# Earlier prefetch of the accumulated partial outputs, and a different spare buffer for the gate ring, in the paired branch products

A Trainium2 kernel in Tile, reviewed for correctness before it was run.

## The reference

~~~python
import math
import jax, jax.numpy as jnp
from jax import lax
import numpy as np
D_MODEL = 1024
BATCH = 1
SEQ = 1024
DEPTH = 1
RWKV_HEADS = 8
RWKV_HD = 64
RWKV_W = RWKV_HEADS * RWKV_HD
DECAY_LORA = 64
ICLR_LORA = 64
VRES_LORA = 32
GATE_LORA = 128
LNX_EPS = 64e-5
SB_HEADS = 8
SB_HD = 64
SB_W = SB_HEADS * SB_HD
SB_BLOCK = 128
MEM_LEN = 256
MEM_HEADS = 4
MEM_HD = 128
MEM_W = MEM_HEADS * MEM_HD
N_BRANCH = 3
BRANCH_W = 512
D_FF = 2816
CONV_W = 3
NORM_EPS = 1e-6
RWKV_SPLITS = (RWKV_W, RWKV_W, RWKV_W, DECAY_LORA, ICLR_LORA, GATE_LORA)
RWKV_COLS = sum(RWKV_SPLITS)
IN_COLS = RWKV_COLS + 3 * SB_W + MEM_W + N_BRANCH * D_MODEL
kernel_name = "hybrid_rwkv7_stickbreak_memxattn_convffn"
def rms_norm(x, g, eps=NORM_EPS):
    xf = x.astype(jnp.float32)
    y = xf * lax.rsqrt(jnp.mean(xf * xf, axis=-1, keepdims=True) + eps)
    return (y * g.astype(jnp.float32)).astype(x.dtype)
def split_heads(t, h, d):
    return t.reshape(t.shape[:-1] + (h, d))
def token_shift(p, mu):
    prev = jnp.pad(p, ((0, 0), (1, 0), (0, 0)))[:, :-1]
    return p + (prev - p) * mu
def rwkv7_recurrence(r, decay, k, v, kk, a):
    b, t, h, n = r.shape
    xs = tuple(jnp.moveaxis(z, 1, 0) for z in (r, decay, k, v, kk, a))
    def step(S, inp):
        r_t, w_t, k_t, v_t, kk_t, a_t = inp
        sa = jnp.einsum('bhij,bhj->bhi', S, -kk_t)
        S = (S * w_t[:, :, None, :]
             + sa[..., None] * (kk_t * a_t)[:, :, None, :]
             + v_t[..., None] * k_t[:, :, None, :])
        y_t = jnp.einsum('bhij,bhj->bhi', S, r_t)
        return S, y_t
    S0 = jnp.zeros((b, h, n, n), jnp.float32)
    _, ys = lax.scan(step, S0, xs)
    return jnp.moveaxis(ys, 0, 1)
def rwkv7_branch(p, mu, w0, w2, a0, a2, g2, k_k, k_a, r_k, lnx_g, lnx_b, v_first, vres):
    dt = p.dtype
    p = token_shift(p, mu)
    idx = list(np.cumsum(RWKV_SPLITS)[:-1])
    r, k, v, wl, al, gl = jnp.split(p, idx, axis=-1)
    f32 = jnp.float32
    w = -jax.nn.softplus(-(w0 + jnp.tanh(wl) @ w2).astype(f32)) - 0.5
    decay = jnp.exp(-jnp.exp(w))
    a = jax.nn.sigmoid((a0 + al @ a2).astype(f32))
    g = jax.nn.sigmoid(gl) @ g2
    if vres is None:
        v_first = v
    else:
        v0, v1, v2 = vres
        v = v + (v_first - v) * jax.nn.sigmoid(v0 + (v @ v1) @ v2)
    kk = split_heads((k * k_k).astype(f32), RWKV_HEADS, RWKV_HD)
    kk = kk / jnp.maximum(jnp.sqrt(jnp.sum(kk * kk, axis=-1, keepdims=True)), 1e-12)
    k = k.astype(f32) * (1.0 + (a - 1.0) * k_a.astype(f32))
    rh = split_heads(r.astype(f32), RWKV_HEADS, RWKV_HD)
    kh = split_heads(k, RWKV_HEADS, RWKV_HD)
    vh = split_heads(v.astype(f32), RWKV_HEADS, RWKV_HD)
    ah = split_heads(a, RWKV_HEADS, RWKV_HD)
    dh = split_heads(decay, RWKV_HEADS, RWKV_HD)
    y = rwkv7_recurrence(rh, dh, kh, vh, kk, ah)
    mean = jnp.mean(y, axis=-1, keepdims=True)
    var = jnp.mean(jnp.square(y - mean), axis=-1, keepdims=True)
    y = (y - mean) * lax.rsqrt(var + LNX_EPS)
    y = y.reshape(y.shape[:2] + (RWKV_W,)) * lnx_g.astype(f32) + lnx_b.astype(f32)
    bonus = jnp.sum(rh * kh * r_k.astype(f32), axis=-1, keepdims=True) * vh
    y = (y + bonus.reshape(y.shape)) * g.astype(f32)
    return y.astype(dt), v_first
def stick_breaking_attention(q, k, v):
    t_len = q.shape[2]
    scale = SB_HD ** -0.5
    outs = []
    for blk in range(t_len // SB_BLOCK):
        start = blk * SB_BLOCK
        end = start + SB_BLOCK
        qb = q[:, :, start:end]
        kb = k[:, :, :end]
        vb = v[:, :, :end]
        z = jnp.einsum('bhqd,bhkd->bhqk', qb, kb).astype(jnp.float32) * scale
        t_idx = start + jnp.arange(SB_BLOCK)
        s_idx = jnp.arange(end)
        mask = s_idx[None, :] < t_idx[:, None]
        log_1mb = jnp.where(mask, jax.nn.log_sigmoid(-z), 0.0)
        log_between = lax.cumsum(log_1mb, axis=3, reverse=True) - log_1mb
        attn = jnp.where(mask, jnp.exp(jax.nn.log_sigmoid(z) + log_between), 0.0)
        outs.append(jnp.einsum('bhqk,bhkd->bhqd', attn.astype(v.dtype), vb))
    return jnp.concatenate(outs, axis=2)
def stick_breaking_branch(p, q_g, k_g):
    b, t, _ = p.shape
    q, k, v = jnp.split(p, 3, axis=-1)
    q = rms_norm(split_heads(q, SB_HEADS, SB_HD), q_g).transpose(0, 2, 1, 3)
    k = rms_norm(split_heads(k, SB_HEADS, SB_HD), k_g).transpose(0, 2, 1, 3)
    v = split_heads(v, SB_HEADS, SB_HD).transpose(0, 2, 1, 3)
    o = stick_breaking_attention(q, k, v)
    return o.transpose(0, 2, 1, 3).reshape(b, t, SB_W)
def memory_branch(q, mem, mem_g, w_kv, q_g, k_g):
    b, t, _ = q.shape
    kv = rms_norm(mem, mem_g) @ w_kv
    mk, mv = jnp.split(kv, 2, axis=-1)
    qh = rms_norm(split_heads(q, MEM_HEADS, MEM_HD), q_g)
    kh = rms_norm(split_heads(mk, MEM_HEADS, MEM_HD), k_g)
    vh = split_heads(mv, MEM_HEADS, MEM_HD)
    s = jnp.einsum('bthd,bmhd->bhtm', qh, kh).astype(jnp.float32) * (MEM_HD ** -0.5)
    pr = jax.nn.softmax(s, axis=-1).astype(vh.dtype)
    o = jnp.einsum('bhtm,bmhd->bthd', pr, vh)
    return o.reshape(b, t, MEM_W)
def conv_ffn(x, g, w_up, conv_w, conv_b, w_down):
    h = rms_norm(x, g) @ w_up
    t = h.shape[1]
    hp = jnp.pad(h, ((0, 0), (CONV_W - 1, 0), (0, 0)))
    acc = conv_b + hp[:, 0:t] * conv_w[0]
    for i in range(1, CONV_W):
        acc = acc + hp[:, i:i + t] * conv_w[i]
    gate, val = jnp.split(acc, 2, axis=-1)
    return (jax.nn.silu(gate) * val) @ w_down
def setup_inputs(seed: int = 0) -> dict:
    key = jax.random.key(seed)
    ks = jax.random.split(key, 40)
    f32 = jnp.float32
    nrm = lambda k, s, sc: jax.random.normal(k, s, f32) * sc
    gain = lambda k, s: 1.0 + 0.05 * jax.random.normal(k, s, f32)
    L = DEPTH
    return {
        "x": nrm(ks[0], (BATCH, SEQ, D_MODEL), 1.0),
        "mem": nrm(ks[1], (BATCH, MEM_LEN, D_MODEL), 1.0),
        "norm1_g": gain(ks[2], (L, D_MODEL)),
        "w_in": nrm(ks[3], (L, D_MODEL, IN_COLS), D_MODEL ** -0.5),
        "shift_mu": jax.random.uniform(ks[4], (L, RWKV_COLS), f32, 0.0, 1.0),
        "decay_w0": jax.random.uniform(ks[5], (L, RWKV_W), f32, -6.0, 1.0),
        "decay_w2": nrm(ks[6], (L, DECAY_LORA, RWKV_W), 0.5 * DECAY_LORA ** -0.5),
        "iclr_a0": nrm(ks[7], (L, RWKV_W), 0.1),
        "iclr_a2": nrm(ks[8], (L, ICLR_LORA, RWKV_W), ICLR_LORA ** -0.5),
        "gate_g2": nrm(ks[9], (L, GATE_LORA, RWKV_W), GATE_LORA ** -0.5),
        "k_k": 0.85 + 0.05 * jax.random.normal(ks[10], (L, RWKV_W), f32),
        "k_a": gain(ks[11], (L, RWKV_W)),
        "r_k": nrm(ks[12], (L, RWKV_HEADS, RWKV_HD), 0.1),
        "lnx_g": gain(ks[13], (L, RWKV_W)),
        "lnx_b": nrm(ks[14], (L, RWKV_W), 0.02),
        "vres_v0": 1.0 + 0.1 * jax.random.normal(ks[15], (L - 1, RWKV_W), f32),
        "vres_v1": nrm(ks[16], (L - 1, RWKV_W, VRES_LORA), RWKV_W ** -0.5),
        "vres_v2": nrm(ks[17], (L - 1, VRES_LORA, RWKV_W), VRES_LORA ** -0.5),
        "sb_q_norm_g": gain(ks[18], (L, SB_HD)),
        "sb_k_norm_g": gain(ks[19], (L, SB_HD)),
        "mem_norm_g": gain(ks[20], (L, D_MODEL)),
        "w_mem_kv": nrm(ks[21], (L, D_MODEL, 2 * MEM_W), D_MODEL ** -0.5),
        "mem_q_norm_g": gain(ks[22], (L, MEM_HD)),
        "mem_k_norm_g": gain(ks[23], (L, MEM_HD)),
        "w_branch": nrm(ks[24], (L, N_BRANCH, BRANCH_W, D_MODEL), BRANCH_W ** -0.5),
        "w_out": nrm(ks[25], (L, D_MODEL, D_MODEL), D_MODEL ** -0.5),
        "norm2_g": gain(ks[26], (L, D_MODEL)),
        "w_up": nrm(ks[27], (L, D_MODEL, 2 * D_FF), D_MODEL ** -0.5),
        "conv_w": nrm(ks[28], (L, CONV_W, 2 * D_FF), CONV_W ** -0.5),
        "conv_b": nrm(ks[29], (L, 2 * D_FF), 0.02),
        "w_down": nrm(ks[30], (L, D_FF, D_MODEL), D_FF ** -0.5),
    }
def reference(x, mem, norm1_g, w_in, shift_mu, decay_w0, decay_w2, iclr_a0, iclr_a2, gate_g2,
              k_k, k_a, r_k, lnx_g, lnx_b, vres_v0, vres_v1, vres_v2, sb_q_norm_g, sb_k_norm_g,
              mem_norm_g, w_mem_kv, mem_q_norm_g, mem_k_norm_g, w_branch, w_out, norm2_g,
              w_up, conv_w, conv_b, w_down):
    b, t, _ = x.shape
    cut = [RWKV_COLS, RWKV_COLS + 3 * SB_W, RWKV_COLS + 3 * SB_W + MEM_W]
    v_first = None
    for l in range(DEPTH):
        h = rms_norm(x, norm1_g[l])
        proj = h @ w_in[l]
        p_rwkv, p_sb, q_mem, gate_logits = jnp.split(proj, cut, axis=-1)
        vres = None if l == 0 else (vres_v0[l - 1], vres_v1[l - 1], vres_v2[l - 1])
        y_a, v_first = rwkv7_branch(p_rwkv, shift_mu[l], decay_w0[l], decay_w2[l], iclr_a0[l],
                                    iclr_a2[l], gate_g2[l], k_k[l], k_a[l], r_k[l], lnx_g[l],
                                    lnx_b[l], v_first, vres)
        y_b = stick_breaking_branch(p_sb, sb_q_norm_g[l], sb_k_norm_g[l])
        y_m = memory_branch(q_mem, mem, mem_norm_g[l], w_mem_kv[l], mem_q_norm_g[l], mem_k_norm_g[l])
        ys = jnp.stack([y_a, y_b.astype(y_a.dtype), y_m.astype(y_a.dtype)], axis=2)
        branch_out = jnp.einsum('btnc,ncd->btnd', ys, w_branch[l])
        gates = jax.nn.sigmoid(gate_logits.reshape(b, t, N_BRANCH, D_MODEL))
        merged = jnp.sum(gates * branch_out, axis=2)
        x = x + merged @ w_out[l]
        x = x + conv_ffn(x, norm2_g[l], w_up[l], conv_w[l], conv_b[l], w_down[l])
    return x
_drawn_inputs = setup_inputs
def setup_inputs(seed=0):
    import zlib
    import numpy as np
    out = dict(_drawn_inputs(seed))
    spreads = {}
    factors = {'decay_w2': 8.0,
     'iclr_a0': 5.247,
     'k_k': 29.008,
     'k_a': 3.461,
     'lnx_g': 17.291,
     'lnx_b': 45.823,
     'sb_q_norm_g': 21.871,
     'sb_k_norm_g': 20.494,
     'mem_norm_g': 8.0,
     'mem_q_norm_g': 8.0,
     'mem_k_norm_g': 8.0,
     'conv_b': 14.842,
     'norm2_g': 5.777}
    for name, (base, spread) in spreads.items():
        noise = np.random.default_rng([zlib.crc32(name.encode()), seed]).standard_normal(out[name].shape)
        drawn = base * np.exp(spread * noise) if base else spread * noise
        out[name] = __import__('jax').numpy.asarray(drawn.astype(out[name].dtype))
    for name, factor in factors.items():
        out[name] = (out[name] * factor).astype(out[name].dtype)
    return out
~~~

## The kernel before

This version passed the check below.

Parts that the change does not touch are left out, as marked.

~~~python
import functools
import itertools
import math
from contextlib import ExitStack
import numpy as np
import concourse.bass as bass
import concourse.tile as tile
from concourse import mybir
from concourse._compat import with_exitstack
F32 = mybir.dt.float32
F32R = mybir.dt.float32r
BF16 = mybir.dt.bfloat16
AF = mybir.ActivationFunctionType
ALU = mybir.AluOpType
AX = mybir.AxisListType
T = 1024
D = 1024
C = 64
NC = T // C
NG = NC // 2
FF = 2816
NF = FF // 128
MEM = 256
SBD = 64
OFF = 19.4
EXPM = math.exp(-0.5)
PCOLS = {}
# ... lines 28 to 35 left out
NPAR = _n
KON = {}
# ... lines 38 to 41 left out
NKON = _n
class Trunk:
# ... lines 44 to 52 left out
    def t4(self, tag="w4", dt=F32, n=1024):
        pool = self.pool_a if tag in ("A", "it") else self.pool_w
        return pool.tile([128, n], dt, name=self.nm(tag), tag=tag, bufs=self.bufs_w[tag])
    def xt(self, name, dt=F32R):
        return self.pool_x.tile([128, 1024], dt, name=self.nm(name), tag="xt", bufs=16)
    def ps(self, tag="g"):
        return self.pool_ps.tile([128, 512], F32, name=self.nm(tag), tag=tag, bufs=self.bufs_p[tag])
    def small(self, tag, shape, dt=F32, bufs=2):
        return self.pool_s.tile(shape, dt, name=self.nm(tag), tag=tag, bufs=bufs)
# ... lines 62 to 64 left out
    def load_w(self, src, after=None):
        raw = self.pool_wt.tile([128, 1024], F32, name=self.nm("wr"), tag="wr", bufs=2)
# ... lines 67 to 84 left out
    def split_w(self, src):
        raw = self.load_w(src)
        hi = self.pool_wt.tile([128, 1024], F32R, name=self.nm("wh"), tag="wh", bufs=2)
        lo = self.pool_wt.tile([128, 1024], F32R, name=self.nm("wl"), tag="wl", bufs=2)
# ... lines 89 to 110 left out
    def behind(self, ins, prev):
        if prev is not None:
            self.tc.add_manual_dep(
# ... lines 114 to 120 left out
    def setup(self):
        nc, tc = self.nc, self.tc
        E = self.ctx.enter_context
        self.pool_c = E(tc.tile_pool(name="const", bufs=1))
        self.bufs_p = {"mm": 4, "g": 4}
        self.pool_ps = E(tc.tile_pool(name="psum", bufs=4, space=bass.MemoryType.PSUM))
        self.pool_d = E(tc.tile_pool(name="dram", bufs=1, space=bass.MemoryType.DRAM))
        self.pool_wt = E(tc.tile_pool(name="weights", bufs=2))
        self.pool_s = E(tc.tile_pool(name="small", bufs=2))
        self.kon = self.pool_c.tile([128, NKON], F32, name="kon")
        self.params = self.pool_c.tile([128, NPAR], F32, name="params")
# ... lines 132 to 137 left out
        self.scr = self.pool_d.tile([4, NG, 128, 1024], F32, name="scr")
        self.mad = self.pool_d.tile([128, 64, 64], F32, name="mad")
        self.vd = self.pool_d.tile([2, 2, NG, 64, 4, 64], F32, name="vd")
        self.td = self.pool_d.tile([2, NG, 2, 64, 2, 128], F32, name="td")
        self.yd = self.pool_d.tile([3, 4, 128, 1024], F32, name="yd")
        self.mrd = self.pool_d.tile([8, 128, 1024], F32, name="mrd")
        self.gsd = self.pool_d.tile([3, 8, 128, 1024], F32, name="gsd")
        self.x2d = self.pool_d.tile([8, 128, 1024], F32, name="x2d")
        self.vmd = self.pool_d.tile([128, 1024], F32, name="vmd")
        self.vsd = self.pool_d.tile([T + 1, 512], F32, name="vsd")
        self.actd = self.pool_d.tile([NF // 2, 7, 128, 512], F32, name="actd")
        self.ggd = self.pool_d.tile([4, 2, 128, 1024], F32, name="ggd")
    def consts(self):
        nc = self.nc
        self.half = self.pool_c.tile([128, 16], F32, name="half")
        nc.vector.memset(self.half, -0.5)
        self.offs = self.pool_c.tile([128, 2], F32, name="offs")
        nc.vector.memset(self.offs[:, 0:1], OFF)
        nc.vector.memset(self.offs[:, 1:2], -OFF)
        self.omm = self.pool_c.tile([128, 14], F32, name="omm")
        nc.vector.tensor_scalar(self.omm, self.par("mu", 0, 14), -1.0, 1.0, ALU.mult, ALU.add)
        self.omka = self.pool_c.tile([128, 4], F32, name="omka")
# ... lines 160 to 167 left out
    def startup(self):
# ... lines 169 to 184 left out
        def load_w(eng):
            raw = self.pool_wt.tile([128, 1024], F32, name=self.nm("wr"), tag="wr", bufs=2)
# ... lines 187 to 191 left out
        def split(i):
            if i < 2:
                hi, lo = (self.pool_wt.tile([128, 1024], F32R, name=self.nm(n), tag=n, bufs=2) for n in ("wh", "wl"))
# ... lines 195 to 277 left out
    def row_norm(self, sq):
# ... lines 279 to 283 left out
        self.rsc = self.pool_c.tile([128, 8], F32, name="rsc")
        self.rsqrt(self.rsc, pst[:, :8], 8, 1.0 / D, 1e-6)
        self.rscn = self.pool_c.tile([128, 8], F32, name="rscn")
        nc.vector.tensor_scalar(self.rscn, self.rsc, -1.0, None, ALU.mult)
        self.rsc2 = self.pool_c.tile([128, 32], F32, name="rsc2")[:, :8]
        nc.vector.tensor_tensor(self.rsc2, self.rsc, self.rsc, ALU.mult)
        self.rbc = self.pool_x.tile([128, 1024], F32, name="rbc", tag="rbc", bufs=1)
# ... lines 291 to 363 left out
    def rwkv_prep(self, p, krv, need):
# ... lines 365 to 383 left out
        P = self.t4("qk")
# ... lines 385 to 521 left out
    def inverse(self):
        nc = self.nc
        X = self.inst
# ... lines 525 to 540 left out
    def stage2(self):
# ... lines 542 to 548 left out
        A, Y, W, S = (slice(o, o + 64) for o in range(0, 256, 64))
# ... lines 550 to 808 left out
    def sb_qk(self, p, out):
# ... lines 810 to 827 left out
        def k_split(i):
            kr = st["k"][1]
            K, KL = st["K"]
# ... lines 831 to 843 left out
        def q_split(i):
            qr = st["q"][1]
            st.setdefault("S", []).append(self.t4("qk", F32R))
            S = st["S"][i]
# ... lines 848 to 861 left out
    def sb_attn(self, qk, need):
# ... lines 863 to 865 left out
        def front(u):
# ... lines 867 to 869 left out
            W = (b + 1) * 128
# ... lines 871 to 880 left out
        def weigh(u):
            W = (units[u][3] + 1) * 128
            sn = st[u]
            self.pinned(nc.vector.tensor_tensor_scan(sn[:, :W][:, ::-1], sn[:, :W][:, ::-1], self.smask[:, 1024 - W :][:, ::-1], 1.0, ALU.mult, ALU.max))
        def mid(u):
            b = units[u][3]
            W = (b + 1) * 128
# ... lines 888 to 1056 left out
            qhi, qlo = self.t4("qk", F32R), self.t4("qk", F32R)
            for i in range(2):
                hs = slice(i * 512, (i + 1) * 512)
                self.pinned(nc.scalar.activation(qhi[:, hs], pp[i], AF.Copy, scale=self.par("memq")))
                self.leave(self.pinned(nc.scalar.activation(sq[:, hs], pp[i], AF.Square)))
                self.pinned(nc.vector.scalar_tensor_tensor(qlo[:, hs], pp[i], self.par("memq"), qhi[:, hs].bitcast(F32), ALU.mult, ALU.subtract))
            st.extend((sq, qhi, qlo))
        def ss():
            sq, qhi, qlo = st
            pst = self.ps("g")
            for j in range(8):
                self.colsum(pst[:, j : j + 1], sq[:, j * 128 : (j + 1) * 128], self.ones[:, 0:1])
            out.extend((qhi, qlo, self.head_norm(pst, 1, 128, 128 ** -0.5)))
        return self.proj_item(self.I["w_in"][26 + h], fin, hook), ss
    def mem_attn(self, mq, need):
        nc = self.nc
        units = [(h, i) for h in range(4) for i in range(2)]
        es = {}
        def front(v):
            h, i = units[v]
            need(f"mq{h}")
            qhi, qlo, f = mq[h]
            e = self.t4("at")
            sm = self.small("sm", [128, 4])
            for b2 in range(2):
                pz = self.ps("g")
                for u in range(2):
                    bs = slice((i * 4 + b2 * 2 + u) * 128, (i * 4 + b2 * 2 + u + 1) * 128)
                    self.mm3([pz[:, u * 256 : (u + 1) * 256]], [qhi[:, bs], qlo[:, bs]],
                             [[kx[:, h * 256 : (h + 1) * 256]] for kx in self.kx], True, True)
                mxt = self.small("mxt", [128, 2])
                self.pinned(nc.vector.tensor_reduce(mxt, pz.rearrange("p (u m) -> p u m", u=2), AX.X, ALU.max))
                fs = slice(i * 4 + b2 * 2, i * 4 + b2 * 2 + 2)
                nb = self.small("nb", [128, 2])
                self.pinned(nc.vector.scalar_tensor_tensor(nb, mxt, -1.0, f[:, fs], ALU.mult, ALU.mult))
                for u in range(2):
                    o = (b2 * 2 + u) * 256
                    self.pinned(nc.scalar.activation(
                        e[:, o : o + 256], pz[:, u * 256 : (u + 1) * 256], AF.Exp, bias=nb[:, u : u + 1],
                        scale=f[:, fs.start + u : fs.start + u + 1], accum_out=sm[:, b2 * 2 + u : b2 * 2 + u + 1]))
            rc = self.small("rc", [128, 4])
            self.pinned(nc.vector.reciprocal(rc, sm))
            for b in range(4):
                self.pinned(nc.vector.tensor_scalar(e[:, b * 256 : (b + 1) * 256], e[:, b * 256 : (b + 1) * 256], rc[:, b : b + 1], None, ALU.mult))
            es[v] = e
        def mid(v):
            e, pT = es[v], self.t4("at")
            for j in range(2):
                pt = self.ps("g")
                for b in range(4):
                    self.transpose(pt[:, b * 128 : (b + 1) * 128], e[:, b * 256 + j * 128 : b * 256 + (j + 1) * 128])
                self.pinned(nc.scalar.activation(pT[:, j * 512 : (j + 1) * 512], pt, AF.Copy))
            es[v] = pT
        def back(v):
            h, i = units[v]
            pT = es.pop(v)
            y = pT[:, 0:512]
            py = self.ps("mm")
            for j in range(2):
                self.mmul(py, self.vm[:, j * 512 + h * 128 : j * 512 + (h + 1) * 128], pT[:, j * 512 : (j + 1) * 512], start=(j == 0), stop=(j == 1))
            self.pinned(nc.scalar.activation(y, py, AF.Copy))
            nc.scalar.dma_start(self.yd[2, h, :, i * 512 : (i + 1) * 512], y)
        for s in range(len(units) + 4):
            if s >= 4:
                back(s - 4)
            if s < len(units):
                front(s)
            yield
            if 2 <= s < len(units) + 2:
                mid(s - 2)
            yield
    def branch_mm(self, d, w, y, out, k):
        ks = slice(k * 256 + (d % 2) * 128, k * 256 + (d % 2) * 128 + 128)
        self.mm3(out, [a[:, ks] for a in w], [[y[k][i][:, h * 512 : (h + 1) * 512] for h in range(2)] for i in range(2)], k == 0, k == 3)
    def branch_pairs(self):
        nc = self.nc
        act = lambda *a, **k: self.pinned(nc.scalar.activation(*a, **k))
        vec = lambda o, a, b, op: self.pinned(nc.vector.tensor_tensor(o, a, b, op))
        gps = lambda o, a, b, op: self.pinned(nc.gpsimd.tensor_tensor(o, a, b, op))
        f = lambda x: x.bitcast(F32)
        two = lambda x: x.rearrange("p (k t) -> p k t", k=2)
        flat = lambda x: x.rearrange("p k t -> p (k t)")
        N, L, R = 8, slice(0, 512), slice(512, 1024)
        seq = [(0, 1)]
        for n in range(N):
            seq += [(n, 6), (n, 2), (n, 5), (n, 7), (n, 4)] + ([(n + 1, 1)] if n + 1 < N else []) + [(n, 3)]
        at = {x: s for s, x in enumerate(seq)}
        st, Y, W, S, G, bank, wh, wl, raws, early, ring, later = {}, {}, {}, {}, {}, {}, [], [], {}, [], [], []
        def load_y(b, tiles):
            raws[b] = [two(t) for t in tiles]
            for q, (k, t) in zip(raws[b], ((0, L), (0, R), (2, L), (2, R))):
                nc.sync.dma_start(f(q), self.yd[b, k : k + 2, :, t].rearrange("k p t -> p k t"))
        def load_first():
            load_y(1, [self.t4("A", dt) for dt in (F32, F32, F32, F32R)])
        def operands(b):
            q11, q12, q21, q22 = raws[b]
            if b == 1:
                st["big"] = self.pool_a.tile([128, 4, 1024], F32R, name="yhi", tag="inst")
            big = [two(st["big"][:, j]) for j in range(4)]
            new = lambda dt=F32R: two(early.pop(0) if early else self.xt("y", dt))
            low = lambda: two(self.t4("A", F32R)) if b == 1 else new()
            sub = lambda o, x, y: vec(o, x, y, ALU.subtract)
            def split(i, q, hi, lo):
                act(hi, f(q), AF.Copy)
                sub(lo, f(q), f(hi))
                Y[b, i] = hi, lo
            yield split(1, q11, big[0], big[1])
            yield sub(q11, q12, q11)
            yield split(2, q21, big[2], big[3])
            t2 = st["t2"] = new(F32)
            sub(t2, f(q22), q11)
            yield sub(q21, t2, q21)
            yield split(6, t2, new(), new())
            yield split(5, q11, new(), new())
            yield sub(q12, f(q22), q12)
            yield split(7, q12, new(), low())
            hi4, hi22 = new(), new()
            yield split(4, q21, hi4, low())
            yield split(3, q22, hi22, q22)
        def tiles(*dts):
            early.extend(self.xt("y", dt) for dt in dts)
        def begin():
            st["y"] = operands(1)
            next(st["y"])
        def load_w(n):
            if n < N:
                W[n] = self.load_w(self.I["w_br"][1 + n // 4, n % 4])
        def quads(n):
            w = W[n].rearrange("p (a k m c) -> p m a k c", a=2, k=2, m=2)
            return w[:, 0, 0], w[:, 0, 1], w[:, 1, 0], w[:, 1, 1]
        def weight_sums(n):
            if n < N:
                a11, a12, a21, a22 = quads(n)
                s1, s2 = S[n] = [st["s"][:, n % 2 * 512 + o : n % 2 * 512 + o + 256].rearrange("p (k c) -> p k c", k=2) for o in (0, 256)]
                gps(s1, a21, a22, ALU.add)
                gps(s2, s1, a11, ALU.subtract)
                gps(a21, a11, a21, ALU.subtract)
        def operand(s, tile, k=None):
            x = tile[s % 8 // 4][:, s % 4 * 256 : s % 4 * 256 + 256]
            return x.rearrange("p (k c) -> p k c", k=2) if k is None else x[:, k * 128 : (k + 1) * 128]
        def weight(s):
            if s >= len(seq):
                return
            n, i = seq[s]
            a11, a12, a21, a22 = quads(n)
            src = {1: a11, 2: a12, 3: S[n][1], 4: a22, 5: S[n][0], 6: S[n][1], 7: a21}[i]
            hi, lo = operand(s, wh), operand(s, wl)
            act(hi, src, AF.Copy)
            gps(lo, src, f(hi), ALU.subtract)
            if i == 6:
                gps(src, a12, src, ALU.subtract)
        def room():
            wh.append(self.pool_wt.tile([128, 1024], F32R, name=self.nm("wh"), tag="wh", bufs=2))
            wl.append(self.pool_wt.tile([128, 1024], F32R, name=self.nm("wl"), tag="wl", bufs=2))
        def w_first():
            room()
            load_w(0)
        def w_next():
            load_w(1)
        def gate(n, r):
            if n < N:
                g = G[n, r] = ring[(n % 2) * 2 + 1 - r]
                nc.sync.dma_start(g, self.gsd[1 + n // 4, n % 4 * 2 + r])
        def old(j):
            if j < 16:
                n, r = j // 2, 1 - j % 2
                nc.sync.dma_start(st["o"][j % 3], self.mrd[n % 4 * 2 + r])
        def put(n, r):
            nc.gpsimd.dma_start(self.mrd[n % 4 * 2 + r], G.pop((n, r)))
            if (n, r) == (2, 0):
                ring[3] = flat(st["t2"])
            gate(n + 2, r)
            if n > 3:
                old(n * 2 + 4 - r)
        def add(n, r):
            if n > 3:
                g = G[n, r]
                for h in (L, R):
                    vec(g[:, h], g[:, h], st["o"][(n * 2 + 1 - r) % 3][:, h], ALU.add)
            later.append([3, n, r])
        def product(s):
            n, i = seq[s]
            key, first = {1: ("A", True), 2: ("A", False), 6: ("B", True), 7: ("B", False), 5: ("C", True), 3: ("C", False), 4: ("D", True)}[i]
            if first:
                bank[n, key] = self.ps("mm")
            o, y = bank[n, key], Y[1 + n // 4, i]
            for k in range(2):
                for pi, (u, v) in enumerate(((0, 0), (0, 1), (1, 0))):
                    self.mmul(o, operand(s, (wh, wl)[u], k), y[v][:, k], start=(first and k == 0 and pi == 0),
                              stop=(k == 1 and pi == 2), skip_group_check=not first)
            p1 = st["t"][0][:, L] if n % 2 else st["t"][1][:, L]
            x2, x3 = st["t"][0][:, R], st["t"][1][:, R]
            if i == 1:
                act(p1, o, AF.Copy)
            elif i == 6:
                vec(x2, o, p1, ALU.add)
            elif i == 5:
                g = G[n, 0]
                vec(g[:, L], bank.pop((n, "A")), g[:, L], ALU.mult)
            elif i == 7:
                vec(p1, o, p1, ALU.add)
                vec(x3, bank[n, "C"], p1, ALU.add)
            elif i == 4:
                vec(p1, p1, o, ALU.subtract)
                g = G[n, 1]
                vec(g[:, L], p1, g[:, L], ALU.mult)
                vec(g[:, R], x3, g[:, R], ALU.mult)
                add(n, 1)
            elif i == 3:
                vec(x2, o, x2, ALU.add)
                g = G[n, 0]
                vec(g[:, R], x2, g[:, R], ALU.mult)
                add(n, 0)
        def run():
            yield
            ring.extend(self.t4() for _ in range(2))
            gate(0, 1)
            gate(0, 0)
            room()
            st["t"] = [self.pool_x.tile([128, 1024], F32, name=self.nm("rbc"), tag="rbc", bufs=1), st["x"]]
            for s in range(4, 7):
                weight(s)
            for s in range(len(seq)):
                product(s)
                n, i = seq[s]
                weight(s + 7)
                if s == 0:
                    self.close_gates()
                    ring.append(self.t4())
                    gate(1, 1)
                if s % 7 == 1:
                    load_w(s // 7 + 2)
                if s % 7 == 5:
                    weight_sums(s // 7 + 2)
                if s in (0, 2):
                    next(st["y"])
                if s == 1:
                    ring.append(flat(raws[1][2]))
                    gate(1, 0)
                for x in later:
                    x[0] -= 1
                while later and not later[0][0]:
                    put(*later.pop(0)[1:])
                if s == 1:
                    load_y(2, [self.xt("q", dt) for dt in (F32, F32, F32, F32R)])
                elif s == 20:
                    st["y"] = operands(2)
                elif 21 <= s <= 31 and s != 27:
                    next(st["y"])
                if s == 31:
                    st["o"] = [flat(x) for x in raws[2][:3]]
                    for j in (8, 9, 10):
                        old(j)
                yield
            for x in later:
                put(*x[1:])
        def sums_first():
            st["x"], st["s"] = self.xt("t", F32), self.xt("s", F32)
            weight_sums(0)
        step = lambda: next(st["y"])
        weights = lambda *ss: lambda: [weight(s) for s in ss]
        hook = lambda *fs: lambda: [g() for g in fs]
        hooks1 = {1: begin, 3: step, 5: step}
        hooks2 = {0: hook(w_first, lambda: tiles(F32, F32R)), 1: hook(step, w_next, lambda: tiles(F32R, F32R)), 2: hook(step, lambda: tiles(F32R, F32R)),
                  3: hook(step, lambda: tiles(F32R, F32R)), 4: sums_first, 5: hook(step, weights(0, 1)), 6: hook(step, weights(2, 3)), 7: lambda: weight_sums(1)}
        return load_first, hooks1, hooks2, run()
    def load_wo(self, k):
        slots = ["qk"] * 4 + ["at"] * 4 + ["it", "sp"] + ["qk"] * 4 + ["at"] * 2
        hl = [self.pool_l.tile([128, 1024], F32R, name="wo_sp", tag="sp", bufs=1) if s == "sp" else self.t4(s, F32R) for s in slots[2 * k : 2 * k + 2]]
        self.wo.append(self.split_raw(self.load_w(self.I["w_out"][k], self.last_go if k > 3 else None), *hl, k > 3))
    def branch_last(self):
        nc = self.nc
        self.wo = []
        y = self.yhl
        self.pin = True
        mg = lambda name, shape: self.pool_l.tile(shape, F32R, name=name, tag="l4")
        self.mg0 = [[mg(f"mg0_{i}_{k}", [128, 2, 512]) for k in range(4)] for i in range(2)]
        self.mg1 = [[[mg(f"mg1_{i}_{t}_{k}", [128, 4, 256]) for k in range(2)] for t in range(2)] for i in range(2)]
        rest = []
        go = {}
        def load(d):
            if d < 8:
                go[d] = self.t4("at"), self.t4()
                nc.sync.dma_start(go[d][0], self.gsd[0, d])
                self.last_go = nc.sync.dma_start(go[d][1], self.mrd[d])
        load(0)
        for d in range(8):
            if d % 2 == 0:
                w = self.split_w(self.I["w_br"][0, d // 2])
            load(d + 1)
            g, o = go.pop(d)
            pp = [self.ps("mm"), self.ps("mm")]
            if d == 0:
                for h in range(2):
                    for i, (a, b) in enumerate(((0, 0), (1, 0), (0, 1))):
                        for k in range(4):
                            self.mmul(pp[h], w[a][:, k * 256 : k * 256 + 128], y[k][b][:, h * 512 : (h + 1) * 512],
                                      start=(i == 0 and k == 0), stop=(i == 2 and k == 3))
            else:
                for k in range(4):
                    self.branch_mm(d, w, y, pp, k)
            if d in (1, 2, 3, 4):
                self.load_wo(d - 1)
            for h in range(2):
                hs = slice(h * 512, (h + 1) * 512)
                self.pinned(nc.vector.tensor_tensor(g[:, hs], pp[h], g[:, hs], ALU.mult))
            while rest:
                rest.pop(0)()
            for h in range(2):
                hs = slice(h * 512, (h + 1) * 512)
                self.pinned(nc.vector.tensor_tensor(g[:, hs], g[:, hs], o[:, hs], ALU.add))
                if h == 0:
                    parts = [[self.mg0[i][d // 2][:, d % 2] for i in range(2)] + [slice(0, 512)]]
                else:
                    parts = [[self.mg1[i][t][d // 4][:, d % 4] for i in range(2)] + [slice(512 + 256 * t, 768 + 256 * t)] for t in range(2)]
                for hi, lo, ts in parts:
                    nc.scalar.activation(hi, g[:, ts], AF.Copy)
                    rest.append(lambda lo=lo, x=g[:, ts], hi=hi: self.pinned(nc.vector.tensor_tensor(lo, x, hi.bitcast(F32), ALU.subtract)))
        while rest:
            rest.pop(0)()
        self.pin = False
    def out_proj(self):
        nc = self.nc
        for k in range(4, 8):
            self.load_wo(k)
        wo = self.wo
        raw0 = self.pool_a.tile([128, 8, 512], F32, name="raw0", tag="inst")
        raw1 = [self.t4("A").rearrange("p (k t) -> p k t", k=2) for _ in range(4)]
        def mm(tts, hooks={}):
            pp = [[self.ps("mm"), self.ps("mm")] for _ in tts]
            for k in range(8):
                for tt, o in zip(tts, pp):
                    if tt < 4:
                        w = [self.mg0[i][k // 2][:, k % 2, tt * 128 : (tt + 1) * 128] for i in range(2)]
                    else:
                        w = [self.mg1[i][tt // 2 - 2][k // 4][:, k % 4, (tt % 2) * 128 : (tt % 2 + 1) * 128] for i in range(2)]
                    self.mm3(o, w,
                             [[wo[k][i][:, n * 512 : (n + 1) * 512] for n in range(2)] for i in range(2)], k == 0, k == 7)
                for tt in hooks.get(k, ()):
                    late(tt)
            return pp
        def norm(tt, pp, mid=None):
            x = self.t4()
            sq = self.t4() if tt < 7 else self.pool_l.tile([128, 1024], F32, name="sq7", tag="sp", bufs=1)
            nc.sync.dma_start(x, self.I["x"][tt * 128 : (tt + 1) * 128, :])
            ss = self.small("ss2", [128, 2])
            for n in range(2):
                ns = slice(n * 512, (n + 1) * 512)
                self.pinned(nc.vector.tensor_tensor(x[:, ns], pp[n], x[:, ns], ALU.add))
                self.pinned(nc.scalar.activation(sq[:, ns], x[:, ns], AF.Square, accum_out=ss[:, n : n + 1]))
            nc.scalar.dma_start(self.x2d[tt], x)
            rs = self.small("rs2", [128, 1])
            if mid:
                mid(0)
            self.pinned(nc.vector.tensor_tensor(rs, ss[:, 0:1], ss[:, 1:2], ALU.add))
            self.rsqrt(rs, rs, 1, 1.0 / D, 1e-6, True)
            if mid:
                mid(1)
            self.pinned(nc.scalar.activation(sq, x, AF.Copy, scale=rs))
            return sq
        def spread(tt, sq):
            tl = slice((tt % 4) * 128, (tt % 4 + 1) * 128)
            for kb in range(2):
                pt = self.ps("g")
                for kk in range(4):
                    k = kb * 4 + kk
                    self.transpose(pt[:, kk * 128 : (kk + 1) * 128], sq[:, k * 128 : (k + 1) * 128])
                for kk in range(4):
                    k = kb * 4 + kk
                    dst = raw0[:, k, tl] if tt < 4 else raw1[k // 2][:, k % 2, tl]
                    src = pt[:, kk * 128 : (kk + 1) * 128]
                    if kk < 2:
                        self.pinned(nc.scalar.activation(dst, src, AF.Copy, scale=self.par("g2", k)))
                    else:
                        self.pinned(nc.vector.tensor_scalar(dst, src, self.par("g2", k), None, ALU.mult))
        def halves(j):
            return [raw0[:, 2 * j : 2 * j + 2], raw0[:, 4 + 2 * j : 6 + 2 * j], raw1[j], raw1[2 + j]]
        def sums(t0, t1, parts=(0, 1)):
            ts = slice(t0, t1)
            tt = lambda *a: self.pinned(nc.vector.tensor_tensor(*a, ALU.subtract))
            for part in parts:
                for j in range(2):
                    b11, b21, b12, b22 = (x[:, :, ts] for x in halves(j))
                    if part == 0:
                        tt(b11, b12, b11)
                        tt(t2[j][:, :, ts], b22, b11)
                    else:
                        tt(b12, b22, b12)
                        tt(b21, t2[j][:, :, ts], b21)
        def high(name, src, ts=slice(0, 512), js=(0, 1)):
            for j in js:
                self.pinned(nc.scalar.activation(self.B[name][0][j][:, :, ts], src[j][:, :, ts], AF.Copy))
        def low(name, src, eng, ts=slice(0, 512), js=(0, 1)):
            for j in js:
                hi, lo = self.B[name][0][j][:, :, ts], self.B[name][1][j][:, :, ts]
                self.pinned(eng.tensor_tensor(lo, src[j][:, :, ts], hi.bitcast(F32), ALU.subtract))
        def operand(name, pool, tag, **kw):
            self.B[name] = [[pool.tile([128, 2, 512], F32R, name=f"B{name}_{i}_{j}", tag=tag, **kw) for j in range(2)] for i in range(2)]
        def late(tt):
            spread(tt, sqs.pop(tt))
            if tt == 3:
                for i in (0, 1):
                    operand(("11", "21")[i], self.pool_l, "l4")
                    high(("11", "21")[i], [halves(j)[i] for j in range(2)])
                low("11", [halves(j)[0] for j in range(2)], nc.gpsimd)
            elif tt == 5:
                sums(0, 256)
            elif tt == 6:
                sums(256, 384)
        def split_t2(j):
            if j:
                high("T2", t2, slice(0, 384), (1,))
            low("T2", t2, nc.vector, slice(0, 384), (j,))
        self.B, sqs = {}, {}
        t2 = [self.pool_wt.tile([128, 2, 512], F32, name=self.nm("t2"), tag="wr", bufs=2) for _ in range(2)]
        self.early = []
        l4 = lambda name, dt: self.pool_l.tile([128, 1024], dt, name=self.nm(name), tag="l4")
        def weights(m, tag):
            w = self.t4(tag)
            nc.sync.dma_start(w, self.I["w_up"][m])
            hi, lo = (self.pool_wt.tile([128, 1024], F32R, name=self.nm(t), tag=t, bufs=2) for t in ("wh", "wl"))
            self.early.append(self.split_raw(w, hi, lo))
# ... lines 1479 to 1505 left out
    def r4(self, tag="r4", dt=F32, n=1024):
        return self.pool_r.tile([128, n], dt, name=self.nm(tag), tag=tag, bufs=self.bufs_r[tag])
    def up_phase(self, raws, t2, operand, high, low, late, sums):
        nc = self.nc
        old, new = slice(0, 384), slice(384, 512)
        operand("T1", self.pool_r, "T2", bufs=4)
        operand("T3", self.pool_r, "T3", bufs=4)
        operand("22", self.pool_r, "T22", bufs=4)
        src = {"T2": t2, "T1": [h[0] for h in raws], "T3": [h[2] for h in raws], "22": [h[3] for h in raws], "T4": [h[1] for h in raws]}
        inst = self.pool_a.tile([128, 8, 512], F32, name="gall", tag="inst")
        sa = inst[:, 4:8]
        g_of = {}
        def g_all(f):
            if f != 1:
                return [inst[:, j] for j in range(4)]
            if f not in g_of:
                ts = [self.pool_l.tile([128, 2, 512], F32, name=self.nm("ga"), tag="l4") for _ in range(2)]
# ... lines 1523 to 1527 left out
        def load(n):
            if n < len(pairs):
                tag, m = ("rw", pairs[n][0]) if n % 2 else ("wr", pairs[n][0])
                pool = self.pool_r if n % 2 else self.pool_wt
                W[n] = [pool.tile([128, 1024], F32, name=self.nm(tag), tag=tag, bufs=2) for _ in range(2)]
# ... lines 1533 to 1537 left out
        def hl(src, pool, tags, n=1024, fixed=False, eng=nc.gpsimd):
            keep = self.pinned if fixed else lambda ins: ins
            hi, lo = (pool.tile([128, n], F32R, name=self.nm(t), tag=t, bufs=16 if t == "l4" else 2) for t in tags)
# ... lines 1541 to 1543 left out
        L, R = slice(0, 512), slice(512, 1024)
# ... lines 1545 to 1559 left out
        def sums3(n):
            keep, eng = engine(n)
            w1, w2 = W[n]
            s4 = st[n, "s4"] = self.pool_r.tile([128, 552], F32, name=self.nm("s4"), tag="s4", bufs=1)[:, :512]
# ... lines 1564 to 1611 left out
        def conv(n, i, u):
            sg = None if pairs[n][2] else self.pool_l.tile([128, 2, 512], F32, name=self.nm("sg"), tag="sp", bufs=1)
# ... lines 1614 to 1635 left out
        def step(n, i):
            if i == 1:
                A = st[n, "A"] = bank()
# ... lines 1639 to 1643 left out
            elif i == 2:
                A = st.pop((n, "A"))
# ... lines 1646 to 1648 left out
            elif i == 5:
                C = st[n, "C"] = bank()
# ... lines 1651 to 1684 left out
            elif i == 3:
                C = st.pop((n, "C"))
# ... lines 1687 to 1700 left out
        def u1_first(n):
            A = st.pop((n, "A"))
# ... lines 1703 to 1716 left out
        late(7)
        hi("T1", old)
        sums(384, 512, (0,))
        hi("T2", new)
        lo("T2", new)
        hi("T1", new)
        lo("T1", full)
        hi("T3", old)
        sums(384, 512, (1,))
        prep2(0)
# ... lines 1727 to 1782 left out
    def down_phase(self):
        nc = self.nc
        NP = NF // 2
# ... lines 1786 to 1788 left out
        us = [self.pool_wt.tile([128, 2, 512], F32, name=self.nm("u23"), tag="wl", bufs=2) for _ in range(2)]
        U = [us[tt // 2][:, tt % 2] for tt in range(4)]
        T, ready = {}, {}
        def t_sums(f):
            w1 = self.r4("u", n=1026)
            w2 = self.pool_wt.tile([128, 1024], F32, name=self.nm("wr"), tag="wr", bufs=2)
            nc.sync.dma_start(w1[:, :1024], self.I["w_down"][2 * f])
            nc.sync.dma_start(w2[:, :512], self.I["w_down"][2 * f + 1, :, 512:1024])
            T[f] = self.pool_l.tile([128, 2, 512], F32, name=self.nm("dT"), tag="l4")
            self.pinned(nc.vector.tensor_tensor(T[f][:, 0], w1[:, 512:1024], w1[:, 0:512], ALU.subtract))
            self.pinned(nc.vector.tensor_tensor(T[f][:, 1], w2[:, :512], T[f][:, 0], ALU.subtract))
        def prep(s):
            i, f = steps[s]
            if s in (2, 3):
                raw = self.pool_l.tile([128, 1024], F32, name=self.nm("draw"), tag="l4")
            else:
                tag = "rw" if s < 2 or s % 3 == 1 else "T22"
                raw = self.pool_r.tile([128, 1024], F32, name=self.nm("draw"), tag=tag, bufs={"rw": 2, "T22": 4}[tag])
# ... lines 1807 to 1815 left out
            A = self.pool_r.tile([128, 2, 512], F32R, name=self.nm("da"), tag="T3", bufs=4)
            Wt = self.pool_r.tile([128, 2, 512], F32R, name=self.nm("dw"), tag="T2", bufs=4)
# ... lines 1818 to 1824 left out
        def xtiles(half, n):
            t = [self.t4("it").rearrange("p (k t) -> p k t", k=2),
                 self.pool_l.tile([128, 2, 512], F32, name=self.nm("dx"), tag="sp", bufs=1)]
# ... lines 1828 to 1881 left out
        for s, (i, f) in enumerate(steps):
# ... lines 1883 to 1901 left out
            elif s == 5:
                keep = self.pool_a.tile([128, 8, 512], F32, name="keep", tag="inst")
# ... lines 1904 to 1920 left out
    def run(self):
# ... lines 1922 to 1924 left out
        self.pool_x = sx.enter_context(tc.tile_pool(name="xp", bufs=1))
        self.pool_a = sr.enter_context(tc.tile_pool(name="ap", bufs=1, side="right"))
        self.bufs_w = {"w4": 3, "A": 4, "qk": 8, "at": 7, "ys": 1, "it": 1}
        self.pc = [self.pool_a.tile([128, NC], F32, name=f"pc{p}") for p in range(4)]
        self.inst = self.pool_a.tile([128, 64, 64], F32, name="inst", tag="inst")
# ... lines 1930 to 1932 left out
        self.pool_w = sw.enter_context(tc.tile_pool(name="w1", bufs=1, side="right"))
# ... lines 1934 to 2001 left out
        self.pool_l = sl.enter_context(tc.tile_pool(name="l4", bufs=16))
# ... lines 2003 to 2006 left out
        self.pool_r = sr.enter_context(tc.tile_pool(name="ff", bufs=2, side="right", reuse_waits="tile"))
# ... lines 2008 to 2011 left out
def layout(inputs):
# ... lines 2013 to 2017 left out
    par = np.concatenate([
        col(g["norm1_g"][0], 8), col(g["shift_mu"][0], 14), col(g["decay_w0"][0], 4), col(g["iclr_a0"][0], 4),
        col(g["k_k"][0], 4), col(g["k_a"][0], 4), col(g["r_k"][0].reshape(-1), 4), col(g["lnx_g"][0], 4), col(g["lnx_b"][0], 4),
        np.tile(g["sb_q_norm_g"][0], 2)[:, None], np.tile(g["sb_k_norm_g"][0], 2)[:, None], col(g["mem_norm_g"][0], 8),
# ... lines 2022 to 2056 left out
def build(nc, arrays):
    I = {k: nc.dram_tensor(f"in_{k}_dram", a.shape, mybir.dt.from_np(a.dtype), kind="ExternalInput").ap() for k, a in arrays.items()}
    out = nc.dram_tensor("out_0_dram", (1, T, D), F32, kind="ExternalOutput").ap()
# ... lines 2060 to 2070 left out
~~~

## The change

The paired seven-product branch multiply handles two branches in turn. The second branch must add to the results the first one left in `mrd`, and those old values are fetched into the second branch's raw-operand tiles. The change spreads the first three fetches over steps 27, 30 and 31 instead of issuing them together at step 31, so that the loads overlap the operand preparation. It also moves the last gate-ring slot to the second branch's `t2` tile at `put(3, 0)`, the call whose gate load first uses that slot.

~~~diff
--- before.py
+++ after.py
@@ -1222,9 +1222,9 @@
                 n, r = j // 2, 1 - j % 2
                 nc.sync.dma_start(st["o"][j % 3], self.mrd[n % 4 * 2 + r])
         def put(n, r):
             nc.gpsimd.dma_start(self.mrd[n % 4 * 2 + r], G.pop((n, r)))
-            if (n, r) == (2, 0):
+            if (n, r) == (3, 0):
                 ring[3] = flat(st["t2"])
             gate(n + 2, r)
             if n > 3:
                 old(n * 2 + 4 - r)
@@ -1302,12 +1302,12 @@
                 elif s == 20:
                     st["y"] = operands(2)
                 elif 21 <= s <= 31 and s != 27:
                     next(st["y"])
-                if s == 31:
+                if s == 27:
                     st["o"] = [flat(x) for x in raws[2][:3]]
-                    for j in (8, 9, 10):
-                        old(j)
+                if s in (27, 30, 31):
+                    old({27: 8, 30: 9, 31: 10}[s])
                 yield
             for x in later:
                 put(*x[1:])
         def sums_first():
~~~

## The check

The check is the build for the chip, then a run in the instruction-level simulator with its race detector on. The run must end, and the outputs must be finite and agree with the reference within bounds. The ways it can end:

A. it passes
B. a data race: two accesses to the same memory (SBUF, PSUM or DRAM) that nothing orders, a PSUM bank conflict among them
C. a semaphore race: a wait that different increments can meet, or an increment or clear that is not ordered with a wait and can change what the wait sees
D. deadlock or hang: instructions wait on each other for ever, whether the build finds the cycle, the simulator stops, or the run times out
E. NaN or inf turns up in an output or on the way
F. wrong values: finite, but they differ from the reference by more than the check allows
G. a read of memory that was never written or still holds another tile's data, or an access out of bounds
H. the build refuses the kernel: no space, an operand or instruction that the hardware rules do not allow, or a check of the builder such as low-precision accumulation
I. the chip stops the program with an error

## The review, before the run

**Step numbers.** `seq` places (n,6), (n,2), (n,5), (n,7), (n,4), (n+1,1), (n,3) at s = 7n+1 … 7n+7. `later` starts at 3 and is decremented in the same trip, so `put(n,1)` runs at 7n+7 and `put(n,0)` at 7n+9.

**Ring change: safe.**
- `put(2,0)` runs at s=23 and `put(3,0)` at s=30.
- `gate(n + 2, r)` uses `ring[(n % 2) * 2 + 1 - r]`. At `put(2,0)` that is `gate(4,0)` on `ring[1]`. `ring[3]` is next needed by `gate(5,0)` at `put(3,0)`, after the new assignment.
- At s=30, `st["t2"]` is the second branch's tile. It is created at s=24 and last read by `split(6, t2, ...)` at s=25, so it is dead by then.

**Slots of tag `xt`: safe.**
- Visible tiles in the pair phase are 8 first-branch operands, `t`, `s` and 4 `q`, which is 14 of 16.
- The second branch needs 10 more. The first branch's `t2` is now released early, where before the second's was released after s=25. Supply at every step is at least what it was, so no new slot deadlock appears.

**DRAM: safe.**
- `old(8)`, `old(9)` and `old(10)` read `mrd[1]`, `mrd[0]` and `mrd[3]`. They were written by `put(0,1)`, `put(0,0)` and `put(1,1)`, at s=7, 9 and 14.
- They are rewritten only by `put(4,*)` and `put(5,1)`. Tile tracks these dependencies.

**Where the prefetch lands: least trusted.** `st["o"] = [flat(x) for x in raws[2][:3]]` gives o[0]=q11, o[1]=q12, o[2]=q21, and `old` writes `st["o"][j % 3]`.

`operands(2)` advances at s=21…26 and 28…31:
- 21: split 1 of q11
- 22: q11 update
- 23: split 2 of q21
- 24: `t2` and q21 update
- 25: split 6 of `t2`
- 26: split 5 of q11, the last operand read of q11
- 28: q12 update
- 29: split 7 of q12, the last operand read of q12
- 30: `yield split(4, q21, hi4, low())`, the last operand read of q21
- 31: split 3 of q22

The new fetches resolve as follows:
- s=30: `old(9)`, 9%3=0, goes to q11, free since 26. Safe.
- s=31: `old(10)`, 10%3=1, goes to q12, free since 29. Safe.
- s=27: `old(8)`, 8%3=2, goes to **q21**, which is still needed at s=30.

The tile free at s=27 is q11, but j=8 selects q21. The DMA replaces the combination computed at s=24 with `mrd[1]`. At s=30 `split(4, ...)` therefore makes hi and lo parts of the first branch's partial output and stores them as `Y[2, 4]`.

Tile sees a plain sequence on one tile: vector write at 24, DMA write at 27, ACT and vector reads at 30. It orders them exactly as written. There is no race, no stale-slot read and no unwritten byte.

**Effect.** `Y[2, 4]` feeds product 4 for n=4…7. There `vec(p1, p1, o, ALU.subtract)` and the gate multiply form `g[:, L]` of `G[n,1]`. Every odd row block of `mrd` is then wrong for tokens 0–511: half the channels over half the tokens. The lost operand is a difference of memory-branch values, whose `mem_norm_g` is scaled by 8, so the error is far above rounding. It continues through `w_out`, the residual, the norm and the FFN. All values involved are finite.

`add(4,1)` at s=33 still finds the right old value in o[2], because split 4 only reads q21.

**Other checks.** PSUM banks and the start/stop flags are untouched. The sync-queue load at s=27 waits only on earlier work, so no cycle forms. Shapes and dtypes of the `old` targets are unchanged.

Chances: A 3%, B 2%, C 1%, D 2%, E 1%, F 89%, G 1%, H 1%, I 0%.

Forecast: F

## The result

The version gave wrong values.

~~~text
output 0 (1, 1024, 1024): relative error 5.612e-01 (under 2e-2 is asked for); farthest at (0, 345, 35): 67.78951263427734 for -25.39287567138672
~~~

## Why

**The fault.** It lies in these lines of the changed hunk (the `st["o"]` assignment itself is unchanged):

- `if s == 27:` followed by `st["o"] = [flat(x) for x in raws[2][:3]]`
- `if s in (27, 30, 31):` followed by `old({27: 8, 30: 9, 31: 10}[s])`

`old(j)` loads into `st["o"][j % 3]`, and 8 % 3 is 2. `raws[2][:3]` is q11, q12, q21, so the fetch at s=27 overwrites q21.

`operands(2)` is created at s=20 and advanced at s=21 to 26 and 28 to 31, ten advances for its ten yields. The fourth, at s=24, leaves in q21 the combination Y11 − Y12 − Y21 + Y22 of the memory branch's four blocks. The ninth, at s=30, is `yield split(4, q21, hi4, low())`, the only use of that combination. Between them the s=27 load replaces it with `mrd[1]`, which holds the first branch's gated product.

The order on that tile is therefore: vector write, DMA write, then ACT and vector reads. Tile keeps conflicting accesses to one tile in the order written. The race detector and the stale-read check thus have nothing to report, and every byte is finite.

`Y[2, 4]` now holds the high and low parts of `mrd[1]`. `product` uses it with i equal to 4 for n=4 to 7, in `vec(p1, p1, o, ALU.subtract)`. The result is gated into `g[:, L]` of `G[n, 1]`. So the four odd 128-row blocks of `mrd` are wrong for tokens 0 to 511.

`w_out` then spreads the error over all channels of those tokens. The three-tap causal convolution can carry it at most two tokens further. The farthest element reported, (0, 345, 35), is at token 345, inside that range. A relative error of 5.612e-01 is far beyond rounding.

**Repair.** No repaired version is shown. The version before the change passed with all three fetches at s=31, after split 4 at s=30 and split 3 in the same trip. Putting them back there removes the fault.

The smallest repair that keeps the new schedule is to reorder the buffers (not run): `st["o"] = [flat(raws[2][k]) for k in (1, 2, 0)]`.

- Fetch 8 at s=27 then goes to q11, last read at s=26.
- Fetch 9 at s=30 goes to q12, last read at s=29.
- Fetch 10 at s=31 goes to q21, last read at s=30 before the fetch.

`add` and the later `old` calls use the same index modulo 3, so they follow the new order. This cures the fault, since every tile is overwritten only after its last use as an operand.

**Lines with nothing to do with it.** Moving `ring[3] = flat(st["t2"])` to `(3, 0)` is harmless by the code. `put(3, 0)` runs at s=30. The second branch's `t2` is last read at s=25, and the next gate load on `ring[3]` is `gate(5, 0)` in that same call. The fetches at s=30 and 31 are also safe as changed: they hit q11, free after s=26, and q12, free after s=29.

**Not settled.** Both edits ran together, so no run separates them; the ring edit is cleared by reading alone. The message gives one element and one relative error, so the confinement to the early tokens is not shown by the run.

## On a chip

It would do the same harm on a chip: the load and the later split would run in the same enforced order, and the kernel would end normally with wrong output for about half the tokens. This rests on the code and on Tile ordering conflicting accesses to one tile as written; no chip run is shown.

## The review in hindsight

The review named the right cause and the right letter. The deciding step was to tabulate the last operand read of each raw tile by step and set it beside the target of each fetch: "The tile free at s=27 is q11, but j=8 selects q21." It then asked how Tile would see the sequence, and concluded that it "orders them exactly as written". That put the forecast on wrong values rather than on a race or a stale read.

The stated extent, tokens 0–511 in odd row blocks, fits the reported element at token 345. One small omission: it listed the FFN among the stages the error passes through without noting that the convolution can reach two tokens past 511. That does not touch the forecast. The slot and ring counts it marked safe are consistent with the run reaching the comparison.

## What to carry to other kernels

When a load into a reused tile is moved earlier, list each tile's last read in its old role by step, and work out with real numbers which tile the ring index selects at that step. The tile that is free first need not be the one that index picks. A framework that orders conflicting accesses as written will faithfully keep an overwrite placed too early, so a race detector has nothing to report there; reading the code or comparing with a reference can show it.
